# A change to a kernel

A Trainium2 kernel in raw Bass. Each change is traced through the code before it is run; then its result is given, and at the end why.

## The inputs

From the reference program:

~~~python
D_MODEL = 1024
BATCH = 1
SEQ = 256
DEPTH = 2
GRID_W = 64
CTX_LEN = 256
N_EVEN = (DEPTH + 1) // 2
N_ODD = DEPTH // 2
D_FF = 4 * D_MODEL
N_MOD = 6
EPS = 1e-6
F32 = jnp.float32
MLA_HEADS = 8
MLA_NOPE = 64
MLA_ROPE = 32
MLA_V = 64
MLA_QK = MLA_NOPE + MLA_ROPE
MLA_Q_RANK = 3 * D_MODEL // 8
MLA_KV_RANK = D_MODEL // 4
ROPE_THETA = 10000.0
Q_BLOCK = 128
GLA_HEADS = 4
GLA_DK = 64
GLA_DV = 128
GLA_GATE_RANK = 16
GLA_GATE_NORM = 16.0
GLA_CHUNK = 64
GDN_HEADS = 8
GDN_DK = 64
GDN_DV = 128
GDN_CONV = 3
GDN_CHUNK = 64
EVEN_SPLITS = (MLA_Q_RANK, MLA_KV_RANK, MLA_ROPE,
               GLA_HEADS * GLA_DK, GLA_HEADS * GLA_DK, GLA_HEADS * GLA_DV, GLA_HEADS * GLA_DV,
               2 * GLA_GATE_RANK)
EVEN_IN = 2240
MIX_WIDTH = MLA_HEADS * MLA_V + GLA_HEADS * GLA_DV
GDN_QKV = 2 * GDN_HEADS * GDN_DK + GDN_HEADS * GDN_DV
ODD_SPLITS = (GDN_QKV, GDN_HEADS * GDN_DV, 2 * GDN_HEADS, 2 * GDN_HEADS)
ODD_IN = 3104
GDN_WIDTH = GDN_HEADS * GDN_DV
HEAD_DIM = 64
def setup_inputs(seed=0):
    out = dict(first_inputs(seed))
    for name, value in second_inputs(seed + 1).items():
        if name != "x":
            out[name + "_2"] = value
    return out
def setup_inputs(seed=0):
    import zlib
    import numpy as np
    out = dict(_drawn_inputs(seed))
    spreads = {}
    factors = {'mla_q_norm': 8.0,
     'mla_kv_norm': 6.1,
     'gla_gate_bias': 5.291,
     'gla_o_norm': 4.798,
     'gdn_o_norm': 3.016,
     'mem_norm_2': 4.318,
     'b_gate_r_2': 42.192,
     'b_gate_i_2': 8.0,
     'sinks_2': 11.147,
     'norm_kv_2': 8.0}
    for name, (base, spread) in spreads.items():
        noise = np.random.default_rng([zlib.crc32(name.encode()), seed]).standard_normal(out[name].shape)
        drawn = base * np.exp(spread * noise) if base else spread * noise
        out[name] = jnp.asarray(drawn.astype(out[name].dtype))
    for name, factor in factors.items():
        out[name] = (out[name] * factor).astype(out[name].dtype)
    return out
~~~

## The kernel

This version passes the check below. Parts that the changes do not touch are left out, as marked.

~~~python
import numpy as np
import concourse.bass as bass
from concourse import mybir
from contextlib import ExitStack
F32 = mybir.dt.float32
F32R = mybir.dt.float32r
I32 = mybir.dt.int32
ALU = mybir.AluOpType
ACT = mybir.ActivationFunctionType
AX = mybir.AxisListType
P = 128
D = 1024
# ... lines 13 to 15 left out
T = LAT + CTX
TB = T // P
NMOD = 6
# ... lines 19 to 23 left out
QR, KVR = 3 * D // 8, D // 4
QB, KVB = QR // P, KVR // P
GH, GDK, GDV, GRANK = 4, 64, 128, 16
GFB = GH * GDK // P
C = 64
# ... lines 29 to 62 left out
        self.sem = ctx.enter_context(nc.semaphore(name))
        self.total = 0
    def take(self, n=1):
        base = self.total
# ... lines 67 to 121 left out
VECTORS = [("c", 2 * KB), ("ada_b", 2 * NMOD * KB), ("norm1_w", 2 * KB), ("norm2_w", 2 * KB), ("final_norm", KB),
           ("mla_q_norm", QB), ("mla_kv_norm", KVB), ("gla_o_norm", 1), ("gdn_conv_w", 3 * 16), ("gdn_o_norm", 1),
# ... lines 124 to 143 left out
def two_block_kernel(nc, d, out):
    ctx = ExitStack()
    with ctx:
# ... lines 147 to 159 left out
        mix = sb("mix", [P, KB, T])
        mod = sb("mod", [P, 2, NMOD * KB, 2])
        gain = sb("gain", [P, 2, 2, KB, 2])
        rstd = sb("rstd", [P, T])
        tmp = sb("tmp", [P, 2, T])
        with nc.sbuf_tensor("arena", [P, ARENA], F32) as arena:
# ... lines 166 to 179 left out
        def vector(name):
            at, n = VCOL[name]
            return vec[:, at:at + n]
# ... lines 183 to 202 left out
        block_done = sig("block_done")
        evac_act, evac_dve = sig("evac_act"), sig("evac_dve")
        sq_act, sq_dve = sig("squares_act"), sig("squares_dve")
        sums_done, root_done, rstd_done = sig("sums_done"), sig("root_done"), sig("rstd_done")
# ... lines 207 to 245 left out
            def wait(self, pe, t, body=None):
                g = self.first + t
                pe.wait_ge(lo_done[g % AHEAD].sem, after(g // AHEAD + 1, body, 1 / AHEAD))
# ... lines 249 to 295 left out
        def product(pe, dst, lhs, rhs, nk, start=True, stop=True, before=None):
            for k in range(nk):
                if before is not None:
                    before(k)
                last = pe.matmul(dst, lhs(k), rhs(k), start=start and k == 0, stop=stop and k == nk - 1)
            return last
        def split_product(pe, dst, lhs, rhs, nk, start=True, stop=True, before=None):
            for k in range(nk):
                if before is not None:
                    before(k)
                pe.matmul(dst, lhs[0](k), rhs[0](k), start=start and k == 0, stop=False)
                pe.matmul(dst, lhs[0](k), rhs[1](k), start=False, stop=False)
                last = pe.matmul(dst, lhs[1](k), rhs[0](k), start=False, stop=stop and k == nk - 1)
            return last
        def split_products(pe, dsts, lhss, rhs, nk, ready, blocks=None, first=0, end=None):
            end = nk - 1 if end is None else end
            for k in range(nk) if blocks is None else blocks:
                ready(k)
                last = [split_product(pe, dst, tuple((lambda _, x=x: x(k)) for x in lhs), tuple((lambda _, x=x: x(k)) for x in rhs),
                                      1, start=k == first, stop=k == end) for dst, lhs in zip(dsts, lhss)]
            return last
        still = ident.rearrange("p (o c) -> p o c", o=1).broadcast_to((P, 2, P))
        def keep_busy(pe, b, n):
            for _ in range(n):
                pe.matmul(bank[b][:, 0:2 * P].rearrange("p (o c) -> p o c", o=2), ident, still, start=True, stop=True)
# ... lines 321 to 338 left out
        class Norm:
            def __init__(self, src, sq, nk, width, features):
                self.src, self.sq, self.nk, self.w, self.n = src, sq, nk, width, features
                self.take()
                self.sum, self.root, self.rstd = sums_done.take(), root_done.take(), rstd_done.take()
            def take(self):
                self.sa, self.sd = sq_act.take((self.nk + 1) // 2), sq_dve.take(self.nk // 2)
            def act_squares(self, act, ready=None):
                for k in range(0, self.nk, 2):
                    if ready is not None:
                        ready(act, k)
                    nc.scalar.activation(self.sq(k), self.src(k), ACT.Square).then_inc(sq_act.sem, 1)
            def dve_squares(self, dve, ready=None):
                for k in range(1, self.nk, 2):
                    if ready is not None:
                        ready(dve, k)
                    nc.vector.tensor_tensor(self.sq(k), self.src(k), self.src(k), ALU.mult).then_inc(sq_dve.sem, 1)
            def pe_sums(self, pe):
                for k in range(self.nk):
                    if k % 2 == 0:
                        pe.wait_ge(sq_act.sem, self.sa + k // 2 + 1)
                    else:
                        pe.wait_ge(sq_dve.sem, self.sd + k // 2 + 1)
                    last = pe.matmul(BSUM[:, 0:self.w], ones, self.sq(k), start=k == 0, stop=k == self.nk - 1)
                last.then_inc(sums_done.sem, 1)
            def act_root(self, act, eps=True):
                act.wait_ge(sums_done.sem, self.sum + 1)
                nc.scalar.activation(rstd[:, 0:self.w], BSUM[:, 0:self.w], ACT.Ln, scale=1.0 / self.n,
                                     bias=eps_col if eps else 0.0).then_inc(root_done.sem, 1)
                act.wait_ge(root_done.sem, self.root + 1)
                nc.scalar.activation(rstd[:, 0:self.w], rstd[:, 0:self.w], ACT.Exp, scale=-0.5)\
                    .then_inc(rstd_done.sem, 1)
            def wait(self, eng):
                eng.wait_ge(rstd_done.sem, self.rstd + 1)
        class Running(Norm):
            def take(self):
                self.sa, self.added = sq_act.take(self.nk), squares_added.take(self.nk - 2)
            def act_square(self, act, n, src):
                nc.scalar.activation(self.sq(n), src, ACT.Square).then_inc(sq_act.sem, 1)
# ... lines 378 to 383 left out
            def pe_sums(self, pe, more=None):
                if more is not None:
                    pe.matmul(BSUM[:, 0:self.w], ones, more, start=True, stop=False)
                pe.wait_ge(squares_added.sem, self.added + self.nk - 2)
                pe.matmul(BSUM[:, 0:self.w], ones, self.sq(0), start=more is None, stop=False)
                pe.wait_ge(sq_act.sem, self.sa + self.nk)
                pe.matmul(BSUM[:, 0:self.w], ones, self.sq(self.nk - 1), start=False, stop=True).then_inc(sums_done.sem, 1)
        def block_of(x, n, s):
            return x[:, bass.ds(n, 1), s].rearrange("p o t -> p (o t)")
        def root_table():
            nc.scalar.preload_act_table_set("natural_log_exp_and_others")
# ... lines 395 to 397 left out
        class Modulated:
            def __init__(self, layer, which, width, kind):
                self.l, self.which, self.w = layer, which, width
# ... lines 401 to 404 left out
            def halves(self, k):
                for z in range(self.parts):
                    yield slice(z * LAT, (z + 1) * LAT), z, mod[:, self.l, 3 * self.which * KB + k, z:z + 1]
            def dve(self, dve, between=None):
                dve.wait_ge(gains_done.sem, 2 * self.l + self.which + 1)
                self.norm.wait(dve)
                for k in range(KB + 1):
                    if between is not None and k == FIRST:
                        between()
                    if k < KB:
                        for s, z, shift in self.halves(k):
                            ins = nc.vector.scalar_tensor_tensor(
                                out=a[:, k, s], in0=h[:, k, s], scalar=gain[:, self.l, self.which, k, z:z + 1],
                                in1=rstd[:, s], op0=ALU.mult, op1=ALU.mult)
# ... lines 419 to 438 left out
        ADA_A = 2 * KB
# ... lines 440 to 445 left out
        ada_a_tiles = ada_tiles(0, 0, ADA_A)
# ... lines 447 to 492 left out
        EARLY = NMOD * KB - ADA_A
        LATE = NMOD * KB
        PER_BODY = 3
        mod_here = [sig(f"modulation_here{s}") for s in range(PER_BODY)]
        mod_used = sig("modulation_used")
        def conditions(x):
            return x[:, 0:4, :].rearrange("p (z k) t -> p z (k t)", z=2)
        def early_w(e):
            s = e % 2
            return two_blocks(a, 4 + 2 * s)
        def late_w(s):
            if s < 2:
                return two_blocks(mix, 4 + 2 * s)
            return tab[:, TURN_AT:TURN_AT + D]
        assert TURN_AT + D <= NTAB
        def two_blocks(x, k):
            return x[:, k:k + 2, :].rearrange("p k t -> p (k t)")
        def dve_features(dve, w, x, to, unread):
            for z in range(2):
                ins = nc.vector.scalar_tensor_tensor(out=(unread, w)[z], in0=w, scalar=1.0, in1=conditions(x)[:, z, :],
                                                     op0=ALU.mult, op1=ALU.mult, accum_out=to(z))
            ins.then_inc(mod_used.sem, 1)
        def dve_early(dve, e):
            if e == 0:
                dve.wait_ge(silu_done.sem, 2)
# ... lines 518 to 524 stand in the diff
                dve.wait_ge(mod_here[s].sem, EARLY_HERE[s] + 16 * (first + body + 1))
            else:
                dve.wait_ge(mod_here[s].sem, after(EARLY_HERE[s] + 16 * (first + 1), loop, 16 / loop[1]))
            n = EARLY + PER_BODY * first + s
            dve.wait_ge(mod_used.sem, n + PER_BODY * body if loop is None else after(n, loop, PER_BODY / loop[1]))
            unread = two_blocks(a, 2) if first < LATE // PER_BODY - 4 else tmp[:, :, :].rearrange("p u t -> p (u t)")
            dve_features(dve, late_w(s), mix, lambda z: mod[:, 1, bass.ds(body * PER_BODY + (first * PER_BODY + s), 1), z:z + 1]
                         .rearrange("p o z -> p (o z)"), unread)
        def sp_conditions(sp, x, n):
            sp.dma_start(x[:, 0:4, :].rearrange("p k t -> p (k t)"), d["cond"].broadcast_to((P, 2 * D)))\
                .then_inc(mod_here[2].sem, 16)
# ... lines 536 to 539 left out
        def sp_early(sp, e):
            if e >= 2:
                sp.wait_ge(mod_used.sem, e - 1)
            sp.dma_start(early_w(e), d["ada_t"][e]).then_inc(mod_here[e % 2].sem, 16)
        def sp_late(sp, body, first, s, loop):
            n = EARLY + PER_BODY * (first - 1) + s + 1
            if loop is None:
                sp.wait_ge(mod_used.sem, n + PER_BODY * body)
            else:
                sp.wait_ge(mod_used.sem, after(n, loop, PER_BODY / loop[1]))
            at = bass.ds(body * PER_BODY + (EARLY + first * PER_BODY + s), 1)
            sp.dma_start(late_w(s), d["ada_t"][at].rearrange("o p k -> (o p) k")).then_inc(mod_here[s].sem, 16)
        def dve_ada(dve, turned, layer, j0, n):
            if turned is None:
                dve.wait_ge(mod_used.sem, EARLY if layer == 0 else EARLY + LATE)
                src = mod[:, layer, j0:j0 + n, :]
            else:
                dve.wait_ge(ada_turned.sem, turned)
                src = ada_columns(layer, j0, n).rearrange("p (j z) -> p j z", z=2)
            bias = vector("ada_b").rearrange("p (l j) -> p l j", l=2)[:, layer, j0:j0 + n]
            link(dve, nc.vector.tensor_tensor(
                mod[:, layer, j0:j0 + n, :], src, bias.rearrange("p (j o) -> p j o", o=1).broadcast_to((P, n, 2)), ALU.add))
            for which, name in ((0, "norm1_w"), (1, "norm2_w")):
                j = (3 * which + 1) * KB
                if not j0 <= j < j0 + n:
                    continue
                w = vector(name).rearrange("p (l k o) -> p l k o", l=2, o=1)[:, layer].broadcast_to((P, KB, 2))
                nc.vector.scalar_tensor_tensor(out=gain[:, layer, which], in0=mod[:, layer, j:j + KB, :], scalar=1.0,
                                               in1=w, op0=ALU.add, op1=ALU.mult).then_inc(gains_done.sem, 1)
        ada_a = Ada(ada_a_tiles, 0, 0, ADA_A, (6, 7))
        n1 = Modulated(0, 0, T, Norm)
        def pe_begin(pe):
            for t in range(2 * KB):
                if t == KB:
                    pe.wait_ge(loaded.sem, 16 * SMALL)
                    n1.norm.pe_sums(pe)
# ... lines 576 to 580 left out
        cq, ckv, kpe = cv(QB, T), cv(KVB, T), cv(T)
# ... lines 582 to 587 left out
        even_tiles = Tiles(18, lambda t: tile_at(w_even, t))
        glow_tiles = Tiles(2, lambda t: tile_at(d["even_glow"], t, GRANK), KB, GRANK)
        even_blocks = [(i, 0, P, (cq, i) if i < QB else (ckv, i - QB)) for i in range(5)] + [(5, 64, ROPE, (kpe, None))]
# ... lines 591 to 593 left out
        even_lin = Linear(evac_act, len(even_blocks), 4)
        def even_sync(n):
# ... lines 596 to 599 left out
            return t, even_tiles.done(t, units - 1 if last else b), units - b if last else 1, last
        def pe_even_in(pe):
            for n in range(FIRST):
                even_tiles.wait(pe, n)
                even_lin.free(pe, n)
            for ins in split_products(pe, [even_lin.bank(n)[:, :] for n in range(FIRST)], [even_tiles.parts(n) for n in range(FIRST)],
                                      split_x(T), KB, lambda k: n1.ready(pe, k)):
                ins.then_inc(block_done.sem, UNITS)
            for n, (t, c0, m, (dst, i)) in enumerate(even_blocks):
# ... lines 609 to 611 left out
                if even_blocks[n - 1][0] != t:
                    even_tiles.wait(pe, t)
                    if dst is gv:
                        even_tiles.wait(pe, t + 1)
                even_lin.free(pe, n)
                o = even_lin.bank(n)
                if dst is gv:
                    ins = split_product(pe, o[:, 0:256].rearrange("p (b c) -> p b c", b=2), split_x(P, i * P),
                                        even_tiles.two(t), KB)
                else:
# ... lines 622 to 627 stand in the diff
                act.wait_ge(block_done.sem, done)
                o = even_lin.bank(n)
                func = ACT.Copy
                if dst is gv:
                    part = (t - 10) // 2
                    o, to = o[:, 0:256], gv[:, i, part * 256:(part + 1) * 256]
                elif dst is kpe:
                    o, to = o[64:64 + ROPE, :], kpe[64:64 + ROPE, :]
                elif dst is glow:
                    if i == 0:
                        act.wait_ge(pool_filled.sem, 1)
                    o, to = o[0:m, :], glow[0:m, i, :]
                else:
# ... lines 641 to 657 stand in the diff
        ranked = sig("ranked")
        cqn, ckvn = mix[:, 0:QB, :], mix[:, QB:QB + KVB, :]
        swing = cv(2 * T)
        norm_q = Norm(lambda k: cq[:, k, :], lambda k: mix[:, QB + KVB + k, :], QB, T, QR)
        norm_kv = Norm(lambda k: ckv[:, k, :], lambda k: swing[:, k * T:(k + 1) * T], KVB, T, KVR)
        w_uq, w_ukv = cv(QB, MH * MQK), cv(KVB, MH * (NOPE + MV))
        mla_here, mla_mm = sig("mla_weights_here"), sig("mla_mm")
        assert cv.at <= 2 * HIDDEN
        cv.at = 2 * HIDDEN
        qT, kT = cv(MH, T), cv(MH, T)
        vt = arena[:, 0:TB * MH * MV].rearrange("p (b f) -> p b f", b=TB)
        mla_end = cv.at
        NPAIRS, NQUADS = MH // 2, MH // 4
        q_lin = Linear(evac_act, NPAIRS + NQUADS)
        kv_lin = Linear(evac_act, NPAIRS + TB)
        rope_mm, rope_done = sig("rope_mm"), sig("rope_done")
# ... lines 674 to 692 stand in the diff
            pe.wait_ge(mla_here.sem, 32)
            for n in range(NQUADS + NPAIRS):
                if n == 0:
                    pe.wait_ge(ranked.sem, QB)
# ... lines 697 to 704 stand in the diff
                product(pe, kv_lin.bank(n)[:, :], lambda k: w_ukv[:, k, n * P:(n + 1) * P], lambda k: ckvn[:, k, :], KVB)\
                    .then_inc(mla_mm.sem, 1)
            heads = [w_ukv[:, k, MH * NOPE:] for k in range(KVB)]
            for tb in range(TB):
                kv_lin.free(pe, NPAIRS + tb)
                product(pe, kv_lin.bank(NPAIRS + tb)[:, :], lambda k: ckvn[:, k, tb * P:(tb + 1) * P], lambda k: heads[k], KVB)\
                    .then_inc(mla_mm.sem, 1)
            for g in range(4):
                if g == 0:
                    pe.wait_ge(evac_act.sem, q_lin.base + NPAIRS + NQUADS)
# ... lines 715 to 720 left out
        def act_mla_project(act):
            for n in range(NQUADS + NPAIRS):
# ... lines 723 to 732 left out
                ins.then_inc(evac_act.sem, 1)
            for n in range(NPAIRS + TB):
# ... lines 735 to 741 left out
                ins.then_inc(evac_act.sem, 1)
# ... lines 743 to 764 left out
        class Attention:
# ... lines 766 to 771 left out
            def wait(self, eng, s, u):
                if u >= 0:
                    eng.wait_ge(s.sem, self.b[s.sem] + u + 1)
# ... lines 775 to 790 left out
            def pe(self, pe, ready):
                n = len(self.units)
                for i in range(n + 4):
# ... lines 794 to 801 left out
                    if i == 2:
                        keep_busy(pe, 1, 5)
# ... lines 804 to 849 left out
        for q0, k0, kn in ((0, 0, T), (LAT, LAT, CTX)):
            for first in range(0, MH, 2):
                for q in range(q0, q0 + LAT, P):
                    for par in range(2):
                        hd = first + par
                        mla_units.append(dict(q=qT[0:MQK, hd, q:q + P], k=kT[0:MQK, hd, k0:k0 + kn],
                                              v=[vt[:, b, hd * MV:(hd + 1) * MV] for b in range(k0 // P, (k0 + kn) // P)],
                                              rows=slice(par * MV, (par + 1) * MV), out=mix[:, first // 2, q:q + P]))
        mla = Attention(mla_units, room)
        def pe_mla(pe):
            def ready(pe, i):
# ... lines 861 to 864 left out
                if i == 0:
                    pe.wait_ge(evac_act.sem, kv_lin.base + NPAIRS + TB)
# ... lines 867 to 869 left out
        def act_mla(act):
            act.wait_ge(mod_used.sem, EARLY)
# ... lines 872 to 883 left out
        ktok = mix[:, 4:4 + 2 * GFB, :].rearrange("p q (t f) -> p q t f", t=TB)
# ... lines 885 to 898 left out
        def pe_gla(pe):
# ... lines 900 to 948 left out
            for f in range(GH // 2):
# ... lines 950 to 956 left out
                if f == 0:
                    keep_busy(pe, 4, 9)
# ... lines 959 to 971 left out
        def act_gla(act):
# ... lines 973 to 981 left out
            for q in range(2 * GFB):
# ... lines 983 to 986 left out
                nc.scalar.activation(tmp[:, q % 2, :], bank[q][:, :], ACT.Exp, scale=-1.0 / 16).then_inc(G["decays"], 1)
# ... lines 988 to 1005 left out
        def dve_gla(dve):
# ... lines 1007 to 1010 left out
            for q in range(2 * GFB):
# ... lines 1012 to 1015 left out
                link(dve, nc.vector.tensor_tensor(kinv[:, q, :], gk[:, f, :], tmp[:, q % 2, :], ALU.mult))
# ... lines 1017 to 1020 left out
            for q in range(2 * GFB):
                z = q // GFB
                for hh in range(2):
# ... lines 1024 to 1026 left out
                    src = bank[6 + hh][:, :].rearrange("p (t i) -> p t i", t=TB)
                    if z == 0:
                        nc.vector.tensor_tensor(ascore[:, hd], src, mask, ALU.mult).then_inc(G["masked"], 1)
                    else:
                        part = tmp[:, hh, :].rearrange("p (t i) -> p t i", t=TB)
                        link(dve, nc.vector.tensor_tensor(part, src, mask, ALU.mult))
# ... lines 1033 to 1052 left out
            for hd in range(GH):
                dve.wait_ge(G["outs"], hd + 1)
                nc.vector.scalar_tensor_tensor(out=mix[:, 4 + hd, :], in0=gout[:, hd, :], scalar=vector("gla_o_norm"),
                                               in1=gg[:, hd, :], op0=ALU.mult, op1=ALU.mult).then_inc(G["gated"], 1)
            for hd in range(GH):
                dve.wait_ge(G["gated"], hd + 1)
                dve.wait_ge(G["roots"], GH + hd + 1)
                nc.vector.tensor_tensor(mix[:, 4 + hd, :], mix[:, 4 + hd, :], groot[:, hd, :], ALU.mult).then_inc(G["merged"], 1)
# ... lines 1061 to 1158 left out
        class Entry(Residual):
# ... lines 1160 to 1172 left out
            def act_roots(self, act):
                act.wait_ge(sums_done.sem, self.norm.sum + 1)
                nc.scalar.activation(rstd[:, 0:LAT], BSUM[:, 0:LAT], ACT.Ln, scale=1.0 / D, bias=eps_col).then_inc(root_done.sem, 1)
                act.wait_ge(root_done.sem, self.norm.root + 1)
                nc.scalar.activation(rstd[:, 0:LAT], rstd[:, 0:LAT], ACT.Exp, scale=-0.5).then_inc(rstd_done.sem, 1)
                act.wait_ge(entry_root.sem, 2)
                nc.scalar.activation(rstd[:, LAT:T], tmp[:, 0, LAT:T], ACT.Ln, scale=1.0 / D).then_inc(entry_root.sem, 1)
                act.wait_ge(entry_root.sem, 3)
                nc.scalar.activation(rstd[:, LAT:T], rstd[:, LAT:T], ACT.Exp, scale=-0.5).then_inc(entry_root.sem, 1)
# ... lines 1182 to 1188 left out
            def dve_sums(self, dve):
                dve.wait_ge(root_done.sem, self.norm.root + 1)
                nc.vector.tensor_scalar(tmp[:, 0, 0:LAT], BSUM[:, 0:LAT], EPS, EPS * EPS * D, ALU.mult, ALU.add).then_inc(entry_root.sem, 1)
                dve.wait_ge(entry_root.sem, 1)
                nc.vector.tensor_tensor(tmp[:, 0, LAT:T], tmp[:, 0, 0:LAT], BSUM[:, LAT:T], ALU.add).then_inc(entry_root.sem, 1)
            def ready(self, pe, k):
                pe.wait_ge(xl_done.sem, self.x_lo + k + 1)
        class Mlp:
# ... lines 1197 to 1224 left out
            def act(self, act, norm):
                for up, down, res, base in self.parts:
                    def empty(i, n, b):
# ... lines 1228 to 1230 left out
                        nc.scalar.activation(tmp[:, u, 0:self.w], up.lin.bank(b)[:, 0:self.w], ACT.Relu).then_inc(relus.sem, 1)
# ... lines 1232 to 1339 left out
        QKT = {2: by_heads(a[:, 4:8, :].rearrange("p k t -> p (k t)"), P), 3: last_QKT}
# ... lines 1341 to 1449 left out
        def act_odd_in(act):
# ... lines 1451 to 1471 left out
            def root(i):
# ... lines 1473 to 1501 left out
            for i in range(VB):
                act.wait_ge(block_done.sem, odd_done(NB_CONV + i))
                nc.scalar.activation(sg[:, i, :], sg_lin.bank(i)[:, 0:LAT], ACT.Copy).then_inc(evac_act.sem, 1)
# ... lines 1505 to 1515 left out
        def dve_odd_in(dve):
# ... lines 1517 to 1539 left out
            def sums():
# ... lines 1541 to 1544 left out
                for cp in range(2):
                    for par in range(2):
                        src = bank[(6, 4)[cp]][half(par), 0:64].rearrange("p (c x) -> p c x", c=TB)
                        src = src.rearrange("p c (z h r) -> p c z h r", z=2, r=2)[:, :, :, :, par]
                        dst = gend[half(par), :, :, :].rearrange("p (c r) z h -> p c r z h", r=2)[:, :, cp]
# ... lines 1550 to 1610 left out
        def pe_gdn_sums(pe, p):
# ... lines 1612 to 1617 left out
            for z, u in units(p):
                if p == 1:
                    pe.wait_ge(evac_act.sem, sg_lin.base + VB)
# ... lines 1621 to 1902 left out
        def dve_gdn_query(dve, p):
            for z, u in units(p):
# ... lines 1905 to 1907 left out
                for par in range(2):
                    for c in range(2):
                        e = DE[p % 2][half(c), z].rearrange("p (h r) c -> p h r c", r=2)[:, :, par, :]
                        dst = QKT[p][half(c), z].rearrange("p (h r) i -> p h r i", r=2)[:, :, par, c * C:(c + 1) * C]
# ... lines 1912 to 1937 left out
        def dve_gdn_out(dve, b):
            h2, par = b // 2, b % 2
            dve.wait_ge(N["o"], b + 1)
            dst = mix[:, :, 0:LAT].rearrange("p (h r) t -> p h r t", r=2)[:, 2 * h2:2 * h2 + 2, par, :]
            nc.vector.tensor_copy(dst, obank(b)[:, :].rearrange("p (h t) -> p h t", h=2)).then_inc(N["oc"], 1)
# ... lines 1943 to 2024 left out
        def pool_gdn(pool):
            pool.wait_ge(loaded.sem, gdn_tables)
            pool.wait_ge(evac_act.sem, sg_lin.base + VB)
# ... lines 2028 to 2181 left out
        class Post:
# ... lines 2183 to 2186 left out
            def act(self, act):
                def empty(i, n, b):
# ... lines 2189 to 2191 left out
                    nc.scalar.activation(block_of(a, n, slice(0, LAT)), o, ACT.Copy).then_inc(evac_act.sem, 1)
# ... lines 2193 to 2201 left out
            def pe_sums(self, pe):
                self.norm.pe_sums(pe, self.more)
            def dve(self, dve, x=None):
                self.proj.walk(dve, split_lo, hold=True)
                dve.wait_ge(evac_act.sem, self.proj.lin.base + KB)
# ... lines 2207 to 2217 left out
        class Blocks:
# ... lines 2219 to 2252 left out
            def dve_scaled(self, dve, n, dst, by):
                dve.wait_ge(block_done.sem, self.done(n))
                nc.vector.tensor_tensor(dst, self.lin.bank(n)[:, 0:LAT], by, ALU.mult).then_inc(evac_dve.sem, 1)
            def act(self, act, n):
# ... lines 2257 to 2259 left out
                dst, func = self.blocks[n] if n < m else (self.tokens[n - m], ACT.Copy)
                nc.scalar.activation(dst, o, func).then_inc(evac_act.sem, 1)
# ... lines 2262 to 2276 left out
        class Grouped:
# ... lines 2278 to 2286 left out
            def wait(self, eng, s, i):
                if i >= 0:
                    eng.wait_ge(s.sem, self.b[s.sem] + i + 1)
# ... lines 2290 to 2341 left out
            def dve(self, dve, between=None, tail=None):
                for i in range(self.n + 3):
                    if i < self.n:
                        g, src = self.groups[i], self.scores(i)
                        self.wait(dve, att_scores, i)
                        self.wait(dve, att_probs, i - 3)
                        if "mask" in g:
# ... lines 2349 to 2352 left out
                            src = self.wide(i)
# ... lines 2354 to 2372 left out
            def act(self, act, tail=None):
                for i in range(self.n + 2):
                    if i < self.n:
                        g = self.groups[i]
                        src, dst = (self.wide(i),) * 2 if "mask" in g else (self.scores(i), self.probs(i))
# ... lines 2378 to 2394 left out
                    nc.gpsimd.tensor_copy(self.wide(i)[:, :, self.groups[i]["nk"]], self.groups[i]["sinks"])\
# ... lines 2396 to 2405 left out
        class Ffn:
# ... lines 2407 to 2423 left out
            def act(self, act, before):
                before.act_next(act, self.pre)
                self.pre.norm.act_root(act)
                def empty(i, n, b):
                    if b % 2 == 0:
                        u = b // 2
                        act.wait_ge(evac_dve.sem, n + (self.up.lin.base + 1))
                        nc.scalar.activation(tmp[:, u, 0:LAT], a[:, 2 + u, 0:LAT], ACT.Silu).then_inc(B["ffn"].sem, 1)
                self.up.walk(act, split_hi, empty, late=True)
                self.post.act(act)
            def dve(self, dve, x=None):
                self.pre.norm.wait(dve)
                nc.vector.tensor_scalar(self.post.more, BSUM[:, 0:LAT], EPS / P, EPS * EPS * D / P, ALU.mult, ALU.add)
                def empty(i, n, b):
                    u = b // 2
                    dve.wait_ge(block_done.sem, self.up.done(n))
                    if b % 2 == 0:
                        nc.vector.tensor_tensor(a[:, 2 + u, 0:LAT], bank[b][:, 0:LAT], rstd[:, 0:LAT], ALU.mult)\
# ... lines 2442 to 2447 left out
                    nc.vector.tensor_tensor(a[:, u, 0:LAT], tmp[:, u, 0:LAT], bank[b][:, 0:LAT], ALU.mult).then_inc(evac_dve.sem, 1)
# ... lines 2449 to 2454 left out
        out_x = [Operand(lambda k: mix[:, k, 0:LAT], KB, slice(0, LAT))]
        out_a = Projection(lambda n, r: dyn(d["w_out_2"][0], n), whole(), KB, LAT, split_x(LAT), evac_act, banks=4, first=4)
# ... lines 2457 to 2466 left out
        for qb, size in ((1, 2), (0, 3)):
            nk = (qb + 1) * P
            for first in range(0, SQH // 2, size):
                for par in range(2):
# ... lines 2471 to 2476 left out
                    swa_groups.append(dict(heads=members, nk=nk, rows=half(par), mask=window[:, 2 * P - nk:2 * P],
                                           sinks=nsink[:, 2 * first + par:2 * (first + size):2],
                                           out=mix[half(par), first:first + size, qb * P:(qb + 1) * P]))
        att_b = Grouped(memory_groups(1) + swa_groups, HD ** -0.5)
        out_x.append(Operand(lambda k: mix[:, k, 0:LAT], KB, slice(0, LAT), [6, 7, 0, 1, 2, 3, 4, 5]))
        out_b = Projection(lambda n, r: dyn(d["w_out_2"][1], n), whole(), KB, LAT, split_x(LAT), evac_act, banks=4, first=4)
# ... lines 2483 to 2510 left out
        def pe_second(pe):
            def entry_ready(pe, k):
                if k == 3:
                    entry.norm.pe_sums(pe)
                entry.ready(pe, k)
            def beside(n):
                if n == 4:
                    pe.wait_ge(entered.sem, 1)
                    mem_norm.pe_sums(pe)
                if n == 7:
                    keep_busy(pe, 7, 4)
# ... lines 2522 to 2543 left out
            post_a.pe_sums(pe)
            keep_busy(pe, 6, 6)
            ffn_a.pe(pe)
            keep_busy(pe, 6, 6)
            def kv_root(n):
                if n == 2:
                    pre_kv.norm.pe_sums(pe)
                else:
                    keep_busy(pe, 6, 4)
                    pre_kv.norm.wait(pe)
                    for b in range(2):
                        ins = pe.matmul(BROOT[:, 2 * b:2 * b + 2], rstd[:, b * P:(b + 1) * P], ident[:, 0:2], start=True, stop=True)
# ... lines 2556 to 2562 left out
            keep_busy(pe, 6, 5)
# ... lines 2564 to 2574 left out
            post_b.pe_sums(pe)
            keep_busy(pe, 6, 6)
            ffn_b.pe(pe)
        def act_second(act):
            mem_norm.act_squares(act, lambda e, k: e.wait_ge(B["mem"].sem, 32))
            cw = vector("conv_w_2").rearrange("p (t n) -> p t n", t=4)
            for n in range(LB):
# ... lines 2582 to 2585 left out
                if n == 3:
                    act.wait_ge(entered.sem, 1)
                    mem_norm.act_root(act)
# ... lines 2589 to 2609 left out
            for n in range(LB, 2 * LB + 2):
# ... lines 2611 to 2615 left out
                if n == 10:
                    act.wait_ge(B["small"].sem, 4)
                    act.wait_ge(B["gate_out"].sem, 2 * LB)
                    root_table()
# ... lines 2620 to 2630 left out
            root_table()
# ... lines 2632 to 2645 left out
            pre_kv.norm.act_root(act)
# ... lines 2647 to 2666 left out
        def dve_second(dve):
            mem_norm.dve_squares(dve, lambda e, k: e.wait_ge(B["mem"].sem, 32))
            cw = vector("conv_w_2").rearrange("p (t n) -> p t n", t=4)
            dve.wait_ge(entry_root.sem, 4)
            for n in range(LB + 1):
                if n < LB:
                    in_a.dve_scaled(dve, n, gr[:, n, :], rstd[:, LAT:T])
# ... lines 2674 to 2692 left out
            for k in range(KB):
                in_a.dve_scaled(dve, LB + k, gelu[:, k, :] if k < LB else mq[:, k - LB, :], rstd[:, LAT:T])
                nc.vector.scalar_tensor_tensor(out=memn[k], in0=mem[k], scalar=vector("mem_norm_2")[:, k:k + 1],
                                               in1=rstd[:, 0:LAT], op0=ALU.mult, op1=ALU.mult).then_inc(B["memn"].sem, 1)
# ... lines 2697 to 2703 left out
            def recurrence(step):
# ... lines 2705 to 2720 left out
                if step == 6:
                    dve.wait_ge(B["gelu"].sem, 1)
                    nc.vector.tensor_tensor(mix[:, 0:LB, 0:LAT], gr[:, :, :], gelu[:, :, :], ALU.mult).then_inc(B["lr_s"].sem, 1)
# ... lines 2724 to 2741 left out
            for n in range(4):
                if n < 2:
                    kv_sh.dve_scaled(dve, n, shk[:, n, :], rstd[:, 0:LAT])
# ... lines 2745 to 2752 left out
            for t in range(in_b.tiles.n):
# ... lines 2754 to 2756 left out
                in_b.dve_scaled(dve, t, qs[:, t, :] if t < 6 else mq[:, t - 6, :], rstd[:, 0:LAT])
# ... lines 2758 to 2772 left out
        def sp_tiles(sp, g):
            def load(t, source, loop=None):
                at = g.ring_first + t
                dst = g.landing(t)
                if g.body is not None:
                    dst = dst[:, 0:g.rows[t % len(g.rows)][1], :]
# ... lines 2779 to 2787 left out
                sp.dma_start(dst, source).then_inc(here[at % RAW].sem, 16)
            if g.body is None:
                for t in range(g.n):
# ... lines 2791 to 2793 left out
                    if g is even_tiles and t == AHEAD + FIRST:
# ... lines 2795 to 2798 left out
                    if g is odd_tiles and t == VB + QKB:
                        sp.wait_ge(mod_used.sem, EARLY + LATE)
                        sp.dma_start(turn(1), d["tab1"]).then_inc(loaded.sem, 16)
                    load(t, g.source(t))
                    nth = t + (even_tiles.n if g is glow_tiles else 0)
                    if g is even_tiles and t == AHEAD + FIRST:
                        sp_early(sp, 2)
                        sp_early(sp, 3)
                    elif g in (even_tiles, glow_tiles) and nth > AHEAD + FIRST:
                        sp_early(sp, nth - 4)
                if g is glow_tiles:
                    for e in range(even_tiles.n + glow_tiles.n - 4, EARLY):
                        sp_early(sp, e)
            else:
                begin = int(held_by(g.ring_first - 1)[0].unsplit)
                side = late_bodies.get(g)
                if side == 0:
                    begin = 1
                    sp.wait_ge(xl_done.sem, even_x.base_lo + KB)
                    sp_conditions(sp, mix, 1)
# ... lines 2819 to 2839 left out
        def _(sp):
            sp.dma_start(vec[:, :], d["vec"]).then_inc(silu_inputs.sem, 16)
            for group in Tiles.every:
                if group is glow_tiles:
# ... lines 2844 to 2861 left out
            pool_second(pool)
        @block.scalar
        def _(act):
            act_silu_c(act)
            root_table()
            n1.norm.act_squares(act, arrived)
            ada_a.act_copy(act, 0)
            n1.norm.act_root(act)
            ada_a.act_copy(act, 1)
            n1.act(act, lambda: [split_hi(act, g) for g in range(FIRST)])
            split_hi(act, FIRST)
# ... lines 2873 to 2882 stand in the diff
            act_rest0(act)
            act_layer1(act)
            act_second(act)
        @block.vector
        def _(dve):
            dve_clear_c(dve)
            n1.norm.dve_squares(dve, arrived)
            dve_ada(dve, ada_a.turned(), 0, 0, ADA_A)
# ... lines 2891 to 2900 stand in the diff
            dve_rest0(dve)
            dve_layer1(dve)
            dve_second(dve)
        @block.tensor
        def _(pe):
# ... lines 2906 to 2915 stand in the diff
            pe_rest0(pe)
            pe_layer1(pe)
            pe_second(pe)
SMALL = 2
WEIGHTS = {"mlp_w1": P, "mlp_w2": P, "even_w_in": P, "mla_w_uq": MH * MQK, "mla_w_ukv": MH * (NOPE + MV),
           "even_w_out": P, "gdn_w_in": P, "gdn_w_out": P, "w_mem_kv_2": P, "w_in_a_2": P, "w_kv_shared_2": P, "w_in_b_2": P,
           "w_out_2": P, "w_ffn_in_2": P, "w_ffn_out_2": P}
PLAIN = ["w_gate_r_2", "w_gate_i_2"]
EVEN_COLS = [P * i for i in range(5)] + [E_KPE - 64] + [E_GQ + P * i for i in range(12)]
def in_tiles(w, cols, starts=None):
# ... lines 2926 to 2995 left out
~~~

## The check

Each version is built for the chip and then run in the instruction-level simulator with its race detector on. The run must end, and the outputs must be finite and agree with the reference within bounds. A version can fail by a data race, a semaphore race, a deadlock, NaN or inf, wrong values, a read of memory that it has not written, or a refusal by the build. The simulator fills memory that was never written with NaN and refuses most reads of bytes that still belong to an earlier tile.

## Change 1, to the kernel above

~~~diff
--- before.py
+++ after.py
@@ -518,7 +518,8 @@
             dve.wait_ge(mod_here[e % 2].sem, 16 * (e // 2 + 1))
             if e > 0:
                 dve.wait_ge(mod_used.sem, e)
-            dve_features(dve, early_w(e), a, lambda z: mod[:, 0, ADA_A + e, z:z + 1], two_blocks(mix, 0 if e < SECOND else 6))
+            unread = tmp[:, :, :].rearrange("p u t -> p (u t)")
+            dve_features(dve, early_w(e), a, lambda z: mod[:, 0, ADA_A + e, z:z + 1], unread)
         EARLY_HERE = (16 * (EARLY // 2), 16 * (EARLY // 2), 32)
         def dve_late(dve, body, first, s, loop):
             if loop is None:
@@ -622,6 +623,11 @@
                     w = glow_tiles.stationary(i) if dst is glow else even_tiles.parts(t)
                     ins = split_product(pe, o[:, :], w, split_x(T), KB)
                 ins.then_inc(block_done.sem, inc)
+                if n == SUMS_Q:
+                    norm_q.pe_sums(pe)
+                if n == SUMS_KV:
+                    norm_kv.pe_sums(pe)
+        SUMS_Q, SUMS_KV = 9, 16
         def act_even_in(act):
             for n, (t, c0, m, (dst, i)) in enumerate(even_blocks):
                 t, done, inc, last = even_sync(n)
@@ -641,17 +647,31 @@
                     o, to = o[:, :], dst[:, i, :]
                     func = ACT.Silu if dst is gg else ACT.Copy
                 nc.scalar.activation(to, o, func).then_inc(evac_act.sem, 1)
+                if n == 5:
+                    root_table()
+                    norm_q.act_squares(act, lambda e, k: e.wait_ge(evac_act.sem, even_lin.base + QB))
+                if n == SUMS_Q + 1:
+                    norm_q.act_root(act)
+                    norm_kv.act_squares(act, lambda e, k: e.wait_ge(evac_act.sem, even_lin.base + QB + KVB))
+                if n == SUMS_KV + 1:
+                    norm_kv.act_root(act)
                 if last:
                     for b in range(2 if dst is gv else 1):
                         if even_tiles.first + t + b + AHEAD < even_end:
                             split_hi(act, even_tiles.first + t + b + AHEAD)
         even_end = glow_tiles.first + glow_tiles.n
-        SECOND = even_tiles.n + glow_tiles.n + 4
         def dve_even_in(dve):
             dve_early(dve, 0)
             dve_early(dve, 1)
             for t in range(AHEAD, even_tiles.n + glow_tiles.n):
                 split_lo(dve, even_tiles.first + t)
+                if t == 10:
+                    norm_q.dve_squares(dve, lambda e, k: e.wait_ge(evac_act.sem, even_lin.base + 5))
+                if t == 14:
+                    dve_ranks(dve, 0)
+                    norm_kv.dve_squares(dve)
+                if t == 18:
+                    dve_ranks(dve, 1)
                 dve_early(dve, t - 2)
         def pool_glow_ones(pool):
             nc.gpsimd.memset(glow[0:GRANK + 1, :, :], 1.0).then_inc(pool_filled.sem, 1)
@@ -674,19 +694,12 @@
         rope_cos = table("mla_rope")[64:96, 0:LAT]
         rope_sin = table("mla_rope")[64:96, LAT:2 * LAT]
         rope_rot = table("mla_rope")[64:96, 2 * LAT:2 * LAT + ROPE]
-        def dve_ranks(dve):
-            r = 0
-            dve.wait_ge(mod_used.sem, SECOND)
-            for norm, src, dst, nk, name in ((norm_q, cq, cqn, QB, "mla_q_norm"), (norm_kv, ckv, ckvn, KVB, "mla_kv_norm")):
-                norm.wait(dve)
-                for k in range(nk):
-                    nc.vector.scalar_tensor_tensor(out=dst[:, k, :], in0=src[:, k, :], scalar=vector(name)[:, k:k + 1],
-                                                   in1=rstd[:, :], op0=ALU.mult, op1=ALU.mult).then_inc(ranked.sem, 1)
-                if norm is norm_q:
-                    norm_kv.dve_squares(dve)
-            for e in range(SECOND, EARLY):
-                dve_early(dve, e)
-            dve_ada(dve, None, 0, ADA_A, EARLY)
+        def dve_ranks(dve, which):
+            norm, src, dst, nk, name = ((norm_q, cq, cqn, QB, "mla_q_norm"), (norm_kv, ckv, ckvn, KVB, "mla_kv_norm"))[which]
+            norm.wait(dve)
+            for k in range(nk):
+                nc.vector.scalar_tensor_tensor(out=dst[:, k, :], in0=src[:, k, :], scalar=vector(name)[:, k:k + 1],
+                                               in1=rstd[:, :], op0=ALU.mult, op1=ALU.mult).then_inc(ranked.sem, 1)
         def pe_mla_project(pe):
             pe.wait_ge(evac_act.sem, even_lin.base + 6)
             pe.matmul(rope_bank(4), rope_rot, kpe[64:96, 0:LAT], start=True, stop=True).then_inc(rope_mm.sem, 1)
@@ -697,8 +710,6 @@
                 q_lin.free(pe, n)
                 product(pe, q_lin.bank(n)[:, :], lambda k: w_uq[:, k, n * P:(n + 1) * P], lambda k: cqn[:, k, :], QB)\
                     .then_inc(mla_mm.sem, 1)
-                if n == 0:
-                    pe.wait_ge(root_done.sem, norm_kv.root + 1)
             pe.wait_ge(ranked.sem, QB + KVB)
             for n in range(NPAIRS):
                 kv_lin.free(pe, n)
@@ -2873,10 +2884,6 @@
             act_conditions(act, a, 0)
             act_even_in(act)
             root_table()
-            norm_q.act_squares(act)
-            norm_q.act_root(act)
-            norm_kv.act_squares(act)
-            norm_kv.act_root(act)
             act_mla_project(act)
             act_mla(act)
             act_gla(act)
@@ -2891,10 +2898,9 @@
             n1.dve(dve, lambda: [split_lo(dve, g) for g in range(FIRST)])
             split_lo(dve, FIRST)
             dve_even_in(dve)
-            norm_q.dve_squares(dve, lambda e, k: e.wait_ge(evac_act.sem, even_lin.base + 5))
-            for e in range(even_tiles.n + glow_tiles.n - 2, SECOND):
+            for e in range(even_tiles.n + glow_tiles.n - 2, EARLY):
                 dve_early(dve, e)
-            dve_ranks(dve)
+            dve_ada(dve, None, 0, ADA_A, EARLY)
             dve_rope(dve)
             dve_mla(dve)
             dve_gla(dve)
@@ -2906,10 +2912,6 @@
             pe_begin(pe)
             keep_busy(pe, 7, 15)
             pe_even_in(pe)
-            keep_busy(pe, 7, 5)
-            norm_q.pe_sums(pe)
-            keep_busy(pe, 7, 2)
-            norm_kv.pe_sums(pe)
             pe_mla_project(pe)
             pe_mla(pe)
             pe_gla(pe)
~~~

### Trace

Step 1. The hunks in order.
- `dve_early`: the throw-away output `unread` moves from `mix` blocks 0-1 or 6-7 to `tmp`.
- `pe_even_in`: `norm_q.pe_sums` after block 9, `norm_kv.pe_sums` after block 16, both into BSUM.
- `act_even_in`: root table and q squares after n=5; q root and kv squares after n=10; kv root after n=17. `SECOND` goes.
- `dve_even_in`: q square at t=10; `dve_ranks(0)` and kv square at t=14; `dve_ranks(1)` at t=18.
- `dve_ranks` is split by `which`; its wait on `mod_used` at SECOND, the trailing earlies and `dve_ada` leave it.
- `pe_mla_project`: the wait on `root_done` goes.
- The scalar, vector and tensor blocks lose the moved calls; DVE runs earlies to EARLY, then `dve_ada`.

Step 2. Sizes and names. `tmp` is [P, 2, T] and T = 512, so the flattened view is 1024 wide, the width of `two_blocks` and of `conditions(x)[:, z, :]`. It is SBUF, F32, and `dve_late` already uses the same view. `SUMS_Q`, `norm_q` and `dve_ranks` are bound in the enclosing function before the block bodies call them. No use of `SECOND` is left in the printed lines. These operands are legal.

Step 3. Loop numbers. SP issues `sp_early` 2 and 3 at t = AHEAD+FIRST and `sp_early(nth - 4)` beyond it; continuity at e=4 gives nth=8, so AHEAD+FIRST=7. DVE has done earlies 0 and 1 before t=AHEAD and does `dve_early(t - 2)`, so AHEAD=4 and FIRST=3. Tiles 0-4 are cq and ckv, tile 5 kpe, tiles 6-9 four further blocks, tiles 10-13 gv (`part = (t - 10) // 2`, token block i, TB=4: eight blocks), tiles 14-17 gg, then two glow blocks. With the natural order gv is n=10..17, gg n=18..21, glow n=22,23. The list itself is left out.

Step 4. Can PE hang at n=9? It waits for `sq_act` (k=0,2) and `sq_dve` (k=1). ACT issues its squares after evacuating block 5, needing `evac_act` at base+3, already met by ACT's own copies. DVE reaches its square after `split_lo(10)`. Slot 10 follows tile 6, finished by PE at n=6; `split_hi(10)` follows ACT's n=6. The square then waits for base+5, block 4. All of this lies before PE's n=9. The earlies up to e=7 depend on SP loads and earlier `mod_used`, and e=0 also on `silu_done`, which ACT raises before `act_even_in`. No cycle.

Step 5. ACT at n=10 has waited for block 10, which PE issues after its q sums, so `act_root` finds `sums_done`. Then the kv squares wait base+5: met. DVE at t=14: slot 14 follows tile 10, whose last use is n=13; `split_hi(14)` comes from ACT after n=13. `norm_q.wait` needs the root at ACT n=10. Then the kv square releases PE at n=16, which came after n=13 anyway. The early before it is e=11, loaded by SP at nth=15, the same distance of two tiles as before the change.

Step 6. At t=18, slot 18 follows tile 14, finished at n=18; ACT has by then passed n=17, where kv root waited only for PE's n=16 sums. `dve_ranks(1)` then proceeds. The last early in the loop is e=17, and the block continues with range(18, 32). SP issues 16 onward after the glow tiles, each needing `mod_used` at e-1. Every wait is met.

Step 7. Is `rstd` overwritten by kv root while q ranks read it? The kv root waits `sums_done`, whose matmul waits `sq_dve` from `norm_kv.dve_squares(dve)`, queued behind `dve_ranks(0)` on DVE. The Trainium skill says the Vector queue is strict FIFO, so the increment of the later square covers the reads of the q ranks before it; a same-engine read-after-write is an exception it names, and this is a write after a read on another engine. Ordered. The n1 readers of `rstd` on DVE precede the q square, so the q root follows them likewise.

Step 8. Is BSUM reused too early? The kv sums wait `sq_act` from squares that ACT issues after the q Ln, whose `root_done` ACT itself has waited on before Exp. Closed.

Step 9. The removed wait: `pe.wait_ge(root_done.sem, norm_kv.root + 1)` held later q products until the kv Ln had read BSUM. Does something replace it? `even_lin` has 4 banks, so `even_lin.free` before block 23 must see block 19 evacuated (its body is not printed). ACT evacuates 18 and 19 after the kv root at n=17, where `act.wait_ge(root_done.sem, self.root + 1)` shows Ln finished. So PE has passed that point before `pe_mla_project` begins.

Step 10. Could BSUM share a bank with `even_lin`, now that Ln reads it while PE writes blocks? A shared bank would be a collision by the Trainium skill. BSUM's definition is left out. Old code ran `keep_busy(pe, 7, 2)` between the q sums and kv sums while Ln read BSUM, so it is not bank 7; `keep_busy(pe, 6, 6)` after `post_a.pe_sums` excludes 6. A four-bank window at 0-3 leaves 4 and 5. Likely disjoint, not proved.

Step 11. Memory: squares in `mix` 5-7, ranks in `mix` 0-4, `swing` in the arena, now written during the projection. Old earlies wrote `mix` 0-1 in this phase. Blocks 2-7 have no reader in the printed lines after the n1 sums, and `late_w` and `sp_conditions(sp, mix, 1)` come later. The x halves come through `split_x`, whose storage is unprinted. `swing` is carved after cq and ckv, so it does not cover them.

Step 12. `tmp`: DVE writes it until e=31, while ACT may be in `act_mla_project`, whose evacuation lines are partly left out. `act_mla` begins with `act.wait_ge(mod_used.sem, EARLY)`, so attention and GLA uses come after. Rope on DVE follows the earlies. Within DVE, `dve.wait_ge(mod_used.sem, e)` separates successive writes. No printed line uses `tmp` inside the window.

Step 13. Does Silu on gg after `root_table()` change values? The Trainium skill says a compiler pass puts a load before each activation that needs one; the old code also ran Silu with the root set loaded first. ACT calls `root_table()` again after `act_even_in`.

Step 14. Removing the SECOND wait: it protected `mix` 0-1 from the discarded output, which no longer goes there. `dve_ada` still waits `mod_used` at EARLY. `ranked` still counts 3 then 2, as PE expects.

Step 15. No fault is found. The riskiest new access is the Ln read of BSUM beside running blocks together with the dropped `root_done` wait; `even_lin.free(pe, n)` over four banks, behind ACT's root at n=17, closes the latter. Residual doubt lies in unprinted bank and buffer placement, where a race would be the first failure. The forecast is that the version passes.

Verdict before the run: it passes the check (chance of passing: 75 in 100).

### Result

The version passed the check.

## Why change 1 passed

A near version failed with a data race:

~~~text
RaceCondition: Single-core race (core 0)
READ(arena) without proper synchronization with prior op WRITE(arena) which is Activation instruction #35, but this READ is only synchronized with Activation instructions through #34.
Prior Instruction I-1627 : ACT Activation wait:S[block_done]>=36 out=[dt.float32@arena_set+1024:[[24576, 128], [1, 512]]] in=[dt.float32@bank2_set:[[512, 128], [1, 512]], 0, 1, 0] func=ActivationFunctionType.Copy  update:S[evac_act]++1
Current Instruction I-1645 : ACT Activation out=[dt.float32@mix_set+3584:[[4096, 128], [1, 512]]] in=[dt.float32@arena_set+1024:[[24576, 128], [1, 512]], 0, 1, 0] func=ActivationFunctionType.Square  update:S[squares_act]++1
~~~

From that version to this one:

~~~diff
--- before.py
+++ after.py
@@ -650,8 +650,8 @@
                 if n == 5:
                     root_table()
-                    norm_q.act_squares(act)
+                    norm_q.act_squares(act, lambda e, k: e.wait_ge(evac_act.sem, even_lin.base + QB))
                 if n == SUMS_Q + 1:
                     norm_q.act_root(act)
-                    norm_kv.act_squares(act)
+                    norm_kv.act_squares(act, lambda e, k: e.wait_ge(evac_act.sem, even_lin.base + QB + KVB))
                 if n == SUMS_KV + 1:
                     norm_kv.act_root(act)
~~~

The easiest place to break is `norm_q.act_squares`, moved from after `act_even_in` to n == 5. ACT there squares `cq` blocks that its own Copy instructions have just written to the arena. In-order issue does not show that a Copy has landed, so a semaphore must. The added `lambda e, k: e.wait_ge(evac_act.sem, even_lin.base + QB)` supplies it: QB is 3, so the copies of blocks 0, 1 and 2 must have incremented `evac_act`.

The near version lacked that argument. Its message pairs I-1627, the Copy from `bank2_set` to arena+1024, with I-1645, the Square to mix+3584. 3584 is block 7 of 512, so k = 2, reading `cq` block 2. The read was ordered only through instruction #34, one short of #35. Likely the waits behind block 5 gave that much: it reuses the bank of block 1, and PE waits for the split of tile 5, which ACT issues after the copy of block 1. The kernel before the change had no such wait either; its squares ran after all evacuations, when later bank reuse likely ordered the early copies.

The rule comes from the message; the skill page's measured same-engine stale reads are mainly on VectorE. The `QB + KVB` wait at n == 10 is probably redundant, since block 10 reusing the bank of block 6 already implies five copies. That split was not run.

The trace in hindsight. The pass was forecast without weighing its main risk. Step 4 decided the matter nearest the cause: it says the squares need "`evac_act` at base+3, already met by ACT's own copies", but uses the wait only to exclude a hang, not as the order between Copy and Square. Step 7 recalls the same-engine read-after-write exception and does not apply it to ACT. Step 15 ranks the BSUM read riskiest instead.

Steps 3, 5, 9, 10, 11 and 12 lean on left-out lines: the block list, `even_lin.free`, BSUM's bank, `split_x` storage and the ACT projection. The pass settles in the simulator the doubts about bank placement, `mix` and `tmp` overlap, and hanging; it does not settle them for the chip.

To carry over. When a consumer is moved to just after its producer on the same ScalarE queue, check for a semaphore wait covering the last producer instruction it reads, because waits inherited from bank reuse may cover only earlier ones.
